# Re-division of PSUM banks 4 to 7 in the attention phase: a two-bank transpose ring and two parity-indexed banks for the value products

A Trainium2 kernel in raw Bass, reviewed for correctness before it was run.

## The reference

~~~python
import math
import jax, jax.numpy as jnp
from jax import lax
import numpy as np
D_MODEL = 1024
BATCH = 1
SEQ = 1024
DEPTH = 1
DEC_BATCH = 8
DEC_SEQ = 1
PAST_LEN = 1024
PAGE_SIZE = 128
DA_HEADS = 4
DA_QK_DIM = 64
DA_V_DIM = 2 * DA_QK_DIM
FX_HEADS = 8
FX_DIM = 64
DA_Q_COLS = DA_HEADS * 2 * DA_QK_DIM
DA_K_COLS = DA_HEADS * 2 * DA_QK_DIM
DA_V_COLS = DA_HEADS * DA_V_DIM
FX_COLS = FX_HEADS * FX_DIM
D_IN = DA_Q_COLS + DA_K_COLS + DA_V_COLS + 3 * FX_COLS + FX_HEADS
MIX_WIDTH = DA_HEADS * DA_V_DIM + FX_HEADS * FX_DIM
D_FF = 2816
CONV_W = 3
ROPE_THETA = 10000.0
Q_BLOCK = 128
NORM_EPS = 1e-6
kernel_name = "hymba_diff_fox_convffn_step"
def _rmsnorm(x, g):
    x32 = x.astype(jnp.float32)
    y = x32 * lax.rsqrt(jnp.mean(x32 * x32, axis=-1, keepdims=True) + NORM_EPS)
    return (y * g.astype(jnp.float32)).astype(x.dtype)
def _rope(x, pos):
    half = x.shape[-1] // 2
    inv = ROPE_THETA ** (-jnp.arange(half, dtype=jnp.float32) / half)
    ang = pos.astype(jnp.float32)[:, None] * inv[None, :]
    cos = jnp.cos(ang)[:, None, :]
    sin = jnp.sin(ang)[:, None, :]
    x32 = x.astype(jnp.float32)
    x1, x2 = x32[..., :half], x32[..., half:]
    return jnp.concatenate([x1 * cos - x2 * sin, x2 * cos + x1 * sin], axis=-1).astype(x.dtype)
def _project(h, w_in, b_f, pos):
    B, S, _ = h.shape
    z = h @ w_in
    o = 0
    qa = z[..., o:o + DA_Q_COLS].reshape(B, S, DA_HEADS, 2, DA_QK_DIM); o += DA_Q_COLS
    ka = z[..., o:o + DA_K_COLS].reshape(B, S, DA_HEADS, 2, DA_QK_DIM); o += DA_K_COLS
    va = z[..., o:o + DA_V_COLS].reshape(B, S, DA_HEADS, DA_V_DIM); o += DA_V_COLS
    qf = z[..., o:o + FX_COLS].reshape(B, S, FX_HEADS, FX_DIM); o += FX_COLS
    kf = z[..., o:o + FX_COLS].reshape(B, S, FX_HEADS, FX_DIM); o += FX_COLS
    vf = z[..., o:o + FX_COLS].reshape(B, S, FX_HEADS, FX_DIM); o += FX_COLS
    f_logit = z[..., o:o + FX_HEADS]
    q1 = _rope(qa[..., 0, :], pos)
    q2 = _rope(qa[..., 1, :], pos)
    ka_rot = jnp.concatenate([_rope(ka[..., 0, :], pos), _rope(ka[..., 1, :], pos)], axis=-1)
    logf = jax.nn.log_sigmoid(f_logit.astype(jnp.float32) + b_f.astype(jnp.float32))
    return q1, q2, ka_rot, va, qf, kf, vf, logf
def _causal_mask(qpos, kpos):
    return kpos[None, :] <= qpos[:, None]
def _diff_attend(q1, q2, k1, k2, v, qpos, kpos, lam):
    scale = DA_QK_DIM ** -0.5
    mask = _causal_mask(qpos, kpos)
    def probs(q, k):
        s = jnp.einsum('bqhd,bkhd->bhqk', q, k, preferred_element_type=jnp.float32) * scale
        s = jnp.where(mask, s, jnp.finfo(jnp.float32).min)
        return jax.nn.softmax(s, axis=-1)
    a = probs(q1, k1) - lam * probs(q2, k2)
    return jnp.einsum('bhqk,bkhe->bqhe', a.astype(v.dtype), v)
def _fox_attend(q, k, v, cq, ck, qpos, kpos):
    scale = FX_DIM ** -0.5
    mask = _causal_mask(qpos, kpos)
    s = jnp.einsum('bqhd,bkhd->bhqk', q, k, preferred_element_type=jnp.float32) * scale
    bias = jnp.transpose(cq, (0, 2, 1))[..., :, None] - jnp.transpose(ck, (0, 2, 1))[..., None, :]
    s = jnp.where(mask, s + bias, jnp.finfo(jnp.float32).min)
    p = jax.nn.softmax(s, axis=-1)
    return jnp.einsum('bhqk,bkhe->bqhe', p.astype(v.dtype), v)
def _prompt_attention(q1, q2, ka, va, qf, kf, vf, cf, lam):
    B, S = q1.shape[0], q1.shape[1]
    n_blocks = S // Q_BLOCK
    kpos = jnp.arange(S)
    k1, k2 = ka[..., :DA_QK_DIM], ka[..., DA_QK_DIM:]
    def block(i):
        s0 = i * Q_BLOCK
        sl = lambda a: lax.dynamic_slice_in_dim(a, s0, Q_BLOCK, axis=1)
        qpos = s0 + jnp.arange(Q_BLOCK)
        oa = _diff_attend(sl(q1), sl(q2), k1, k2, va, qpos, kpos, lam)
        of = _fox_attend(sl(qf), kf, vf, sl(cf), cf, qpos, kpos)
        return oa, of
    oa, of = lax.map(block, jnp.arange(n_blocks))
    unblock = lambda o: jnp.moveaxis(o, 0, 1).reshape(B, S, o.shape[3], o.shape[4])
    return unblock(oa), unblock(of)
def _merge(oa, of, subln_g, lam_init, w_o):
    B, S = oa.shape[0], oa.shape[1]
    oa = _rmsnorm(oa, subln_g) * (1.0 - lam_init)
    o = jnp.concatenate([oa.reshape(B, S, -1), of.reshape(B, S, -1)], axis=-1)
    return o @ w_o
def _conv_ffn(x, prev, pre_g, w_gate, w_up, conv_w, conv_b, w_down, post_g):
    h = _rmsnorm(x, pre_g)
    g = h @ w_gate
    u = h @ w_up
    S = g.shape[1]
    gp = jnp.concatenate([prev.astype(g.dtype), g], axis=1)
    c = conv_b
    for j in range(CONV_W):
        c = c + conv_w[j] * gp[:, j:j + S]
    a = jax.nn.gelu(c, approximate=True) * u
    out = a @ w_down
    return x + _rmsnorm(out, post_g), gp[:, -(CONV_W - 1):]
def setup_inputs(seed: int = 0) -> dict:
    key = jax.random.key(seed)
    ks = iter(jax.random.split(key, 40))
    f32 = jnp.float32
    nrm = lambda shape, s=1.0: jax.random.normal(next(ks), shape, f32) * s
    n_pages = PAST_LEN // PAGE_SIZE
    n_pool = (DEC_BATCH * n_pages * 5) // 4
    perm = jax.random.permutation(next(ks), n_pool)[:DEC_BATCH * n_pages]
    page_table = perm.reshape(DEC_BATCH, n_pages).astype(jnp.int32)
    return {
        "x_prompt": nrm((BATCH, SEQ, D_MODEL)),
        "x_sample": nrm((DEC_BATCH, DEC_SEQ, D_MODEL)),
        "cache_diff_k": nrm((DEPTH, n_pool, PAGE_SIZE, DA_HEADS, 2 * DA_QK_DIM)),
        "cache_diff_v": nrm((DEPTH, n_pool, PAGE_SIZE, DA_HEADS, DA_V_DIM)),
        "cache_fox_k": nrm((DEPTH, n_pool, PAGE_SIZE, FX_HEADS, FX_DIM)),
        "cache_fox_v": nrm((DEPTH, n_pool, PAGE_SIZE, FX_HEADS, FX_DIM)),
        "cache_fox_logf": jax.nn.log_sigmoid(3.0 + nrm((DEPTH, n_pool, PAGE_SIZE, FX_HEADS))),
        "state_ffn_conv": nrm((DEPTH, DEC_BATCH, CONV_W - 1, D_FF)),
        "page_table": page_table,
        "attn_pre_g": 1.0 + nrm((DEPTH, D_MODEL), 0.02),
        "w_in": nrm((DEPTH, D_MODEL, D_IN), D_MODEL ** -0.5),
        "b_f": 3.0 + nrm((DEPTH, FX_HEADS), 0.1),
        "lam_q1": nrm((DEPTH, DA_QK_DIM), 0.1),
        "lam_k1": nrm((DEPTH, DA_QK_DIM), 0.1),
        "lam_q2": nrm((DEPTH, DA_QK_DIM), 0.1),
        "lam_k2": nrm((DEPTH, DA_QK_DIM), 0.1),
        "subln_g": 1.0 + nrm((DEPTH, DA_V_DIM), 0.02),
        "w_o": nrm((DEPTH, MIX_WIDTH, D_MODEL), MIX_WIDTH ** -0.5),
        "attn_post_g": 1.0 + nrm((DEPTH, D_MODEL), 0.02),
        "ffn_pre_g": 1.0 + nrm((DEPTH, D_MODEL), 0.02),
        "w_gate": nrm((DEPTH, D_MODEL, D_FF), D_MODEL ** -0.5),
        "w_up": nrm((DEPTH, D_MODEL, D_FF), D_MODEL ** -0.5),
        "conv_w": nrm((DEPTH, CONV_W, D_FF), CONV_W ** -0.5),
        "conv_b": nrm((DEPTH, D_FF), 0.02),
        "w_down": nrm((DEPTH, D_FF, D_MODEL), D_FF ** -0.5),
        "ffn_post_g": 1.0 + nrm((DEPTH, D_MODEL), 0.02),
    }
def reference(x_prompt, x_sample, cache_diff_k, cache_diff_v, cache_fox_k, cache_fox_v,
              cache_fox_logf, state_ffn_conv, page_table, attn_pre_g, w_in, b_f,
              lam_q1, lam_k1, lam_q2, lam_k2, subln_g, w_o, attn_post_g, ffn_pre_g,
              w_gate, w_up, conv_w, conv_b, w_down, ffn_post_g):
    f32 = jnp.float32
    B, S = x_prompt.shape[0], x_prompt.shape[1]
    DB, DS = x_sample.shape[0], x_sample.shape[1]
    past_len = page_table.shape[1] * PAGE_SIZE
    pos_p = jnp.arange(S)
    pos_s = past_len + jnp.arange(DS)
    kpos_s = jnp.arange(past_len + DS)
    xp, xs = x_prompt, x_sample
    pk_a, pv_a, pk_f, pv_f, plf, pconv = [], [], [], [], [], []
    sk_a, sv_a, sk_f, sv_f, slf, sconv = [], [], [], [], [], []
    for l in range(DEPTH):
        lam_init = 0.8 - 0.6 * math.exp(-0.3 * l)
        lam = (jnp.exp(jnp.sum(lam_q1[l].astype(f32) * lam_k1[l].astype(f32)))
               - jnp.exp(jnp.sum(lam_q2[l].astype(f32) * lam_k2[l].astype(f32))) + lam_init)
        h = _rmsnorm(xp, attn_pre_g[l])
        q1, q2, ka, va, qf, kf, vf, logf = _project(h, w_in[l], b_f[l], pos_p)
        cf = jnp.cumsum(logf, axis=1)
        oa, of = _prompt_attention(q1, q2, ka, va, qf, kf, vf, cf, lam)
        xp = xp + _rmsnorm(_merge(oa, of, subln_g[l], lam_init, w_o[l]), attn_post_g[l])
        prev0 = jnp.zeros((B, CONV_W - 1, D_FF), xp.dtype)
        xp, conv_p = _conv_ffn(xp, prev0, ffn_pre_g[l], w_gate[l], w_up[l], conv_w[l],
                               conv_b[l], w_down[l], ffn_post_g[l])
        pk_a.append(ka); pv_a.append(va); pk_f.append(kf); pv_f.append(vf)
        plf.append(logf); pconv.append(conv_p)
        h = _rmsnorm(xs, attn_pre_g[l])
        q1s, q2s, kas, vas, qfs, kfs, vfs, logfs = _project(h, w_in[l], b_f[l], pos_s)
        gather = lambda c: c[l][page_table].reshape((DB, past_len) + c.shape[3:])
        ka_all = jnp.concatenate([gather(cache_diff_k).astype(kas.dtype), kas], axis=1)
        va_all = jnp.concatenate([gather(cache_diff_v).astype(vas.dtype), vas], axis=1)
        kf_all = jnp.concatenate([gather(cache_fox_k).astype(kfs.dtype), kfs], axis=1)
        vf_all = jnp.concatenate([gather(cache_fox_v).astype(vfs.dtype), vfs], axis=1)
        lf_all = jnp.concatenate([gather(cache_fox_logf).astype(f32), logfs], axis=1)
        cf_all = jnp.cumsum(lf_all, axis=1)
        oa_s = _diff_attend(q1s, q2s, ka_all[..., :DA_QK_DIM], ka_all[..., DA_QK_DIM:],
                            va_all, pos_s, kpos_s, lam)
        of_s = _fox_attend(qfs, kf_all, vf_all, cf_all[:, past_len:], cf_all, pos_s, kpos_s)
        xs = xs + _rmsnorm(_merge(oa_s, of_s, subln_g[l], lam_init, w_o[l]), attn_post_g[l])
        xs, conv_s = _conv_ffn(xs, state_ffn_conv[l], ffn_pre_g[l], w_gate[l], w_up[l],
                               conv_w[l], conv_b[l], w_down[l], ffn_post_g[l])
        sk_a.append(kas); sv_a.append(vas); sk_f.append(kfs); sv_f.append(vfs)
        slf.append(logfs); sconv.append(conv_s)
    return (xp, xs,
            jnp.stack(pk_a), jnp.stack(pv_a), jnp.stack(pk_f), jnp.stack(pv_f),
            jnp.stack(plf), jnp.stack(pconv),
            jnp.stack(sk_a), jnp.stack(sv_a), jnp.stack(sk_f), jnp.stack(sv_f),
            jnp.stack(slf), jnp.stack(sconv))
_drawn_inputs = setup_inputs
def setup_inputs(seed=0):
    import zlib
    import numpy as np
    out = dict(_drawn_inputs(seed))
    spreads = {}
    factors = {'lam_q2': 8.0,
     'subln_g': 3.59,
     'attn_post_g': 3.51,
     'ffn_pre_g': 2.781,
     'conv_b': 5.025,
     'ffn_post_g': 16.997,
     'cache_fox_logf': 2.99}
    for name, (base, spread) in spreads.items():
        noise = np.random.default_rng([zlib.crc32(name.encode()), seed]).standard_normal(out[name].shape)
        drawn = base * np.exp(spread * noise) if base else spread * noise
        out[name] = __import__('jax').numpy.asarray(drawn.astype(out[name].dtype))
    for name, factor in factors.items():
        out[name] = (out[name] * factor).astype(out[name].dtype)
    return out
~~~

## The kernel before

This version failed with a data race:

~~~text
PsumBankConflict: PSUM bank conflict (core 0): DVE READ(PS) and the earlier PE WRITE(PS) both use PSUM bank 7, partitions 0-31, and nothing orders them: the earlier instruction is PE instruction #1613 and engine DVE is only synchronized with PE instructions through #1607. Two engines may not access one 2048-byte PSUM bank within the same 32-partition quadrant at the same time, reads included and whether or not their bytes overlap (here partitions 0-127 on PE and 0-127 on DVE): the bank is one single-ported RAM per partition and the hardware does not arbitrate. On trn2 the NEFF runs to completion and NRT reports TRAINIUM_NC_ERROR_TYPE_PSUM_COLLISION (NRT_EXEC_COMPLETED_WITH_ERR, code 1004), a colliding read can return corrupted data and a colliding Activation or DVE write is mostly dropped; measured for every pairing of a PE write, an Activation read or write and a DVE read or write in one block, clean across quadrants and across banks. Order the two with a semaphore wait, or put them on different banks. (neuron-cc's scheduler fences such pairs, in a pass concourse does not run; Tile serializes the accesses to each PSUM bank.)
Prior Instruction I-7427 :  PE Matmult out=[dt.float32@PS_set+3968:[[4096, 128], [1, 128]]] in=[dt.float32@v_rows_54_5075_set+128:[[2048, 128], [1, 128]], dt.float32@a_t_58_5431_set+2176:[[6144, 128], [1, 128]]] start_tensor_calc=False stop_tensor_calc=True tile_size=(128, 128) tile_position=(0, 0)  update:S[b_pv_done]++1
[cut]
~~~

Parts that the change does not touch are left out, as marked.

~~~python
import math
from contextlib import ExitStack
import numpy as np
import concourse.bass as bass
from concourse import mybir
F32 = mybir.dt.float32
F32R = mybir.dt.float32r
BF16 = mybir.dt.bfloat16
I32 = mybir.dt.int32
ALU = mybir.AluOpType
ACT = mybir.ActivationFunctionType
AX = mybir.AxisListType.X
P = 128
D = 1024
KC = D // P
SEQ = 1024
NT = SEQ // P
DB = 8
TOK = SEQ + DB
THIRD = TOK // 3
PAGES = 8
PAST = PAGES * P
NPOOL = DB * PAGES * 5 // 4
MAPS = 8
HD = 64
GRP = MAPS * HD
FF = 2816
FC = FF // P
EPS = 1e-6
LAM_INIT = 0.8 - 0.6 * math.exp(0.0)
SCALE = HD ** -0.5
NEG = -1e37
THETA = 10000.0
LO_ROW = 32
QA, KA, QF, KF, VA, VF = range(6)
BLOCK_COL = {QA: 0, KA: 512, VA: 1024, QF: 1536, KF: 2048, VF: 2560}
ORDER = [QA, QF, KA, KF, VA, VF]
F_COL = 3072
C_ID, C_MASK, C_SUFFIX, C_ONES, C_HM, C_SELB, C_SIGN, C_ROPE, C_SELH = (
    0, 128, 256, 384, 512, 1024, 1032, 1040, 1040 + 9 * P)
C_END = C_SELH + MAPS * P
# ... lines 42 to 85 left out
HT_BYTES = 4 * KC * TOK
R_HI, R_LO = 0, HT_BYTES
R_ID = 2 * HT_BYTES + 512
R_SMALL = R_ID + 512
R_F = R_SMALL + 256
R_PT = R_F + 864
R_OS = R_SMALL + 1408
R_FREE = R_OS + 4 * D
R_LF = R_OS + 1024
R_WO = R_FREE + 4 * NT * D
R_ZS = R_FREE + 4 * (4 * KC * GRP + 6 * GRP + 6 * GRP + (NT + 1) * P + KC * P)
R_SCORES = R_ZS + 4 * (6 * GRP + 8 * GRP)
R_ROPE = R_ZS - 4 * (KC * P + (NT + 1) * P)
R_TMP = R_ROPE - 8 * GRP
def project(nc, io, place):
# ... lines 101 to 107 left out
    RAW = 3
# ... lines 109 to 116 left out
    KP = 4
    kpage = view(place.at(o, "k_page", KP * 2 * GRP), s=KP, n=2 * GRP)
    x_sb = [place.at(at, f"x{n}", D) for n, at in enumerate((o, o + 4 * D, R_TMP - 16 * GRP, R_TMP - 8 * GRP))]
    XS = len(x_sb)
# ... lines 121 to 132 left out
    sem = lambda n: io["ctx"].enter_context(nc.semaphore("a_" + n))
# ... lines 134 to 150 left out
    PS = io["PS"]
# ... lines 152 to 155 left out
    NS = NT + 1
# ... lines 157 to 169 left out
    with nc.Block() as block:
        @block.sync
        def _(sp):
# ... lines 173 to 179 left out
            sp.dma_start(g_bc[:, :], io["attn_pre_g"].to_broadcast([P, D])).then_inc(consts_in, 16)
            sp.dma_start(ident[:, :], io["consts"][:, C_ID:C_ID + P]).then_inc(consts_in, 16)
            load_x(1)
            load_x(2)
# ... lines 184 to 204 left out
            def load_page(g):
# ... lines 206 to 213 left out
                for kind, cache in enumerate((io["c_dk"], io["c_fk"])):
                    sp.dma_start(kpage[:, g % KP, kind * GRP:(kind + 1) * GRP],
                                 cache[bass.ds(page * P, P), :]).then_inc(kp_in[g % KP], 16)
            sp.wait_ge(consts_in, 64)
# ... lines 218 to 257 left out
        def _(act):
# ... lines 259 to 264 left out
            def hi_part(t):
                n = P if t < NT else DB
                for half in range(2):
# ... lines 268 to 271 left out
                    if t == NT:
                        act.wait_ge(zeroed, 2)
                        act.activation(ht_hi[:, 4 * half:4 * half + 4, SEQ:], src, ACT.Copy).then_inc(hi_done, 1)
                    act.activation(dst, src, ACT.Copy).then_inc(hi_done, 1)
            def w_split(q):
                i, pair = divmod(q, 4)
# ... lines 278 to 280 left out
                if i == 1:
                    act.wait_ge(f_prod, 1)
                act.activation(w_hi[:, i % 2, 2 * pair:2 * pair + 2, :], raw[:, q % RAW, :, :], ACT.Copy).then_inc(w_hi_done, 1)
            square(0)
            square(1)
            act.wait_ge(f_in, 32)
            act.activation(wf_hi, wf_raw, ACT.Copy).then_inc(wf_done, 1)
            for t in range(2, NS):
                square(t)
# ... lines 290 to 295 left out
            act.wait_ge(f_prod, 1)
            act.activation(ft.rearrange("p (i n) -> p i n", n=THIRD), PS[0:MAPS, 4:7, 0:THIRD], ACT.Copy).then_inc(ft_done, 1)
            pending = None
            for j, (i, t) in enumerate(steps):
# ... lines 300 to 305 left out
                if t == NT:
                    act.activation(zraw[0:DB, j % 2, :], bank[LO_ROW:LO_ROW + DB, :], ACT.Copy).then_inc(evac, 1)
                elif is_rope(i, t):
                    act.activation(zraw[:, j % 2, :], bank, ACT.Copy).then_inc(evac, 1)
                else:
                    act.wait_ge(stored[slot], 16 * ((i * NT + t) // 2))
                    act.activation(zst[:, slot, :], bank, ACT.Copy).then_inc(evac, 1)
                if pending is not None:
                    pending()
# ... lines 315 to 443 left out
        def _(pe):
            pe.wait_ge(consts_in, 64)
            for t in range(NS):
                n = P if t < NT else DB
                pe.wait_ge(xn_done, t + 1)
                for half in range(2):
                    if t >= 2:
                        pe.wait_ge(lo_done, 2 * (t - 2) + half + 1)
                    for k in range(4):
                        c = (4 * half + k) * P
                        ins = pe.transpose(PS[:, 4 + 2 * (t % 2) + half, k * n:k * n + n], xn[0:n, t % 2, c:c + P], ident[0:n, 0:n])
                    ins.then_inc(tr_done, 1)
            pe.wait_ge(lo_done, 2 * NS)
# ... lines 457 to 463 left out
            for j, (i, t) in enumerate(steps):
# ... lines 465 to 477 left out
                if j == 1:
                    pe.wait_ge(ft_done, 1)
                    for u in range(NS):
                        n = P if u < NT else DB
                        ins = pe.transpose(PS[0:n, 7, u * MAPS:(u + 1) * MAPS], ft[:, u * P:u * P + n], ident[0:MAPS, 0:MAPS])
                    ins.then_inc(f_done, 1)
VP_PLACES = ([R_FREE + 8 * GRP * s for s in range(4)]
             + [R_FREE + 4 * (4 * KC * GRP) + 8 * GRP * s for s in range(3)]
             + [8 * GRP * s for s in range(4)] + [R_WO + 4 * (4 + s) * D for s in range(4)])
VP, VP_EARLY = len(VP_PLACES), 7
def value_pages(io, place):
    slots = [place.at(at, f"v_page{s}", 2 * GRP) for s, at in enumerate(VP_PLACES)]
    if "vp_in" not in io:
        io["vp_in"] = [(io["ctx"].enter_context(io["nc"].semaphore(f"d_vp_in{s}")), 0) for s in range(VP - len(io["loads_through"]))] + io["loads_through"]
    vp_in = io["vp_in"]
    def slot(g):
        return slots[g % VP][:, :]
    def load(sp, g):
        page = sp.value_load(io["pt_sb"][0:1, g:g + 1], min_val=0, max_val=NPOOL - 1)
        for kind, cache in enumerate((io["c_dv"], io["c_fv"])):
            sp.dma_start(slot(g)[:, kind * GRP:(kind + 1) * GRP], cache[bass.ds(page * P, P), :]).then_inc(vp_in[g % VP][0], 16)
    return slot, vp_in, load
def decode_constants(io, place):
    consts = place.at(R_ROPE, "consts", C_ROPE - C_SUFFIX)
    lamv = view(place.at(R_TMP, "lam_vectors", 6 * HD), v=6, n=HD)
    if "d_consts_in" not in io:
        io["d_consts_in"] = io["ctx"].enter_context(io["nc"].semaphore("d_consts_in"))
    def load(sp):
        sp.dma_start(consts[:, :], io["consts"][:, C_SUFFIX:C_ROPE]).then_inc(io["d_consts_in"], 16)
        for n, name in enumerate(("lam_q1", "lam_k1", "lam_q2", "lam_k2")):
            sp.dma_start(lamv[:, n, :], io[name].to_broadcast([P, HD])).then_inc(io["d_consts_in"], 16)
    return consts, lamv, io["d_consts_in"], load
def attention_inputs(io, place):
    o = R_WO
    qk = view(place.at(o, "qk_rows", 2 * 2 * NT * P), s=2, a=2, t=NT, n=P); o += 16 * NT * P
    o += 16 * NT * P
    vr = view(place.at(o, "v_rows", 2 * NT * P), s=2, t=NT, n=P); o += 8 * NT * P
    probs = view(place.at(o, "probs", 6 * SEQ), s=6, n=SEQ); o += 24 * SEQ
    assert o <= R_ZS
    craw = probs[:, 2, 0:4 * P].rearrange("p (a h n) -> p a h n", a=2, h=2)
    selraw = probs[:, 3, :]
    if "b_load_in" not in io:
        io["b_load_in"] = [io["ctx"].enter_context(io["nc"].semaphore(f"b_{n}")) for n in ("load_in0", "load_in1", "consts_in")]
# ... lines 521 to 527 left out
    def load_unit(sp, u, parts=(0, 1, 2)):
        q, c, kc = io["q_dram"], u * P, u % 4 * P
        k, v = (io["o_dk"], io["o_dv"]) if u < 4 else (io["o_fk"], io["o_fv"])
        k_q_v = ((qk[:, u % 2, 0, :, :], k, kc), (qk[:, u % 2, 1, :, :], q, c), (vr[:, u % 2, :, :], v, kc))
        for dst, src, at in [k_q_v[n] for n in parts]:
            sp.dma_start(dst, src[:, at:at + P].rearrange("(t p) c -> p t c", p=P)).then_inc(load_in[u % 2], 16)
    return qk, vr, probs, craw, selraw, load_in, consts_in, load_constants, load_unit
def decode(nc, io, place):
    ident = place.at(R_ID, "ident", P)
    zs = view(place.at(R_ZS, "z_sample", 6 * GRP), g=6, n=GRP)
    scores = place.at(R_SCORES, "scores", 2 * DB * PAGES * MAPS)
# ... lines 539 to 562 left out
    PS = io["PS"]
    DOUT, FB, MT, MC, NM, LC, OD, OF = (PS[:, n, :] for n in (0, 1, 2, 3, 4, 5, 6, 7))
    mx, mxc, l_r, coef, lam = (cols[:, n:n + 1] for n in range(5))
    lsum = cols[:, 6:8]
    sem = lambda n: io["ctx"].enter_context(nc.semaphore("d_" + n))
# ... lines 568 to 570 left out
    v_used = sem("v_used")
    diag8 = ident[0:DB, 0:DB].rearrange("p (k b m) -> p k b m", k=1, m=1).to_broadcast([DB, 2, DB, MAPS])
    with nc.Block() as block:
        @block.sync
# ... lines 575 to 590 left out
        def _(act):
# ... lines 592 to 599 left out
            for b in range(DB):
                act.activation(epad[:, 1, b * PAGES:(b + 1) * PAGES, b * MAPS:(b + 1) * MAPS], sc5[:, 1, b, :, :], ACT.Copy).then_inc(padded, 1)
        @block.vector
        def _(dve):
# ... lines 604 to 637 left out
            step(dve.tensor_tensor(mx, mx, MC[:, 0:1], ALU.max))
            step(dve.tensor_scalar(diag[:, :], ident[:, :], mx, -1.0, ALU.mult, ALU.mult))
            assert count[0] == io["D_DIAG"]
            dve.wait_ge(nm_done, 1)
# ... lines 642 to 669 left out
        def _(pe):
# ... lines 671 to 680 left out
            pe.wait_ge(v_step, io["D_M1"])
            pe.transpose(MT[:, 0:P], m1[:, :], ident[:, :]).then_inc(mt_done, 1)
            pe.matmul(MC[:, 0:1], npad[0:DB, :], ones[0:DB, 0:1], start=True, stop=True).then_inc(mt_done, 1)
            pe.wait_ge(v_step, io["D_DIAG"])
# ... lines 685 to 703 left out
def output_weights(place):
    parts = (("wo_raw", R_WO, F32), ("wo_hi", R_WO + 4 * KC * D, F32R), ("wo_lo", R_WO, F32R))
    return [view(place.at(at, name, KC * D, dt), k=KC, n=D) for name, at, dt in parts]
def attend(nc, io, place):
    ident = place.at(R_ID, "ident", P)
    small = place.at(R_SMALL, "small", 64)
    neg_lam = small[:, 50:51]
    f_sb = place.at(R_F, "f_tmp", 3 * (NT + 1) * MAPS)
    o = 0
    kt = view(place.at(o, "k_t", 2 * SEQ), s=2, n=SEQ); o += 8 * SEQ
    qt = view(place.at(o, "q_t", 2 * SEQ), s=2, n=SEQ); o += 8 * SEQ
    at = view(place.at(o, "a_t", 3 * 2 * SEQ), s=3, m=2, k=NT, q=P); o += 24 * SEQ
    asum = view(place.at(o, "a_sum", 2 * SEQ), s=2, n=SEQ); o += 8 * SEQ
    ot = view(place.at(o, "o_transposed", 2 * P), s=2, q=P); o += 8 * P
    assert o <= R_ID
    o = R_FREE
    o_all = view(place.at(o, "o_all", NT * D), t=NT, n=D); o += 4 * NT * D
    assert o == R_WO
    qk_rows, vr, probs, craw, selraw, load_in, consts_in, _, load_unit = attention_inputs(io, place)
    o += 40 * NT * P + 24 * SEQ
    wo_raw = output_weights(place)[0]
# ... lines 725 to 731 left out
    PS = io["PS"]
    sem = lambda n: io["ctx"].enter_context(nc.semaphore("b_" + n))
    consts_done, ones_done, lft_done, cb_step = map(sem, ["consts_done", "ones_done", "lft_done", "cb_step"])
    t_done, act_evac, dve_evac, wo_in = map(sem, ["t_done", "act_evac", "dve_evac", "wo_in"])
    qk_done = [sem("qk_done0"), sem("qk_done1")]
    max_done, exp_done, l_step, a_ready, pv_done, pv_copy, back_done, o_done = map(
        sem, ["max_done", "exp_done", "l_step", "a_ready", "pv_done", "pv_copy", "back_done", "o_done"])
    UNITS = 8
    NJ = UNITS * NT
# ... lines 741 to 743 left out
    PREP = (("k", 0), ("k", 1), ("q", 0), ("q", 1))
    blocks_of = lambda t: [(c, min(4, t + 1 - c)) for c in range(0, t + 1, 4)]
    def prep_at(J):
        u, n = unit(J) + 1, tile(J) - 4
        return (u,) + PREP[n] if n >= 0 and u < UNITS else None
    turns = [(None, u, kind, half) for u, (kind, half) in ((0, p) for p in PREP)]
    for J in range(NJ + 2):
        if J < NJ and prep_at(J):
            turns.append((None,) + prep_at(J))
        if J >= 2:
            turns += [(J - 2, m, c, nblk) for m in range(1 + fox(J - 2)) for c, nblk in blocks_of(tile(J - 2))]
    on_act = [(b[2] == "q") if b[0] is None else b[1] == 0 for b in turns]
    act_count, dve_count = [0], [0]
    for x in on_act:
        act_count.append(act_count[-1] + x)
        dve_count.append(dve_count[-1] + (not x))
    t_end = [1 + max(n for n, b in enumerate(turns) if b[0] == J) for J in range(NJ)]
    p_end = [1 + max(n for n, b in enumerate(turns) if b[0] is None and b[1] == u) for u in range(UNITS)]
# ... lines 762 to 768 left out
    def s_psum(J, m):
        n = (tile(J) + 1) * P
        w = tile(J) // 4 + 1
        first = s_bank[J] + m * w
        return PS[:, first:first + w, :].rearrange("p b c -> p (b c)")[:, 0:n]
    with nc.Block() as block:
        @block.sync
        def _(sp):
            for u in range(2, UNITS):
                sp.wait_ge(t_done, p_end[u - 2])
                sp.wait_ge(pv_done, NT * (u - 1))
                load_unit(sp, u)
            for s in (1, 0):
                if s == 0:
                    sp.wait_ge(t_done, p_end[UNITS - 1])
                sp.dma_start(wo_raw[:, 4 * s:4 * s + 4, :], io["w_o"].rearrange("(k p) n -> p k n", p=P)[:, 4 * s:4 * s + 4, :]).then_inc(wo_in, 16)
            sp.wait_ge(wo_in, 32)
        @block.gpsimd
        def _(pool):
            pool.memset(cb[:, :].bitcast(F32), 0.0).then_inc(ones_done, 1)
            pool.memset(ones, 1.0).then_inc(ones_done, 1)
        def evacuate(eng, copy, done, n):
            J = turns[n][0]
            eng.wait_ge(t_done, n + 1)
            if J is None:
                _, u, kind, half = turns[n]
                if u >= 2:
                    for m in range(2):
                        eng.wait_ge(qk_done[m], NT * (u - 1))
                copy((kt, qt)[kind == "q"][:, u % 2, half * 512:half * 512 + 512], PS[:, 4 + n % 3, :]).then_inc(done, 1)
            else:
                _, m, c, nblk = turns[n]
                if J >= 3:
                    eng.wait_ge(pv_done, J - 2)
                copy(at[:, J % 3, m, c:c + nblk, :], PS[:, 4 + n % 3, 0:nblk * P].rearrange("p (k q) -> p k q", q=P)).then_inc(done, 1)
        @block.scalar
        def _(act):
            b = 0
            act.wait_ge(consts_in, 80)
            act.activation(cid[:, :, :, :], craw, ACT.Copy).then_inc(consts_done, 1)
            act.activation(selh[:, :, :], selraw.rearrange("p (h n) -> p h n", n=P), ACT.Copy).then_inc(consts_done, 1)
            def turned(to):
                nonlocal b
                while b < to:
                    if on_act[b]:
                        kind = turns[b][2]
                        evacuate(act, lambda dst, src: act.activation(dst, src, ACT.Copy, scale=SCALE if kind == "q" else 1.0), act_evac, b)
                    b += 1
            turned(len(PREP))
            for J in range(NJ + 4):
                if J < NJ:
                    for m in range(2):
                        act.wait_ge(max_done, 2 * J + m + 1)
                        if J >= 3 and not fox(J - 3):
                            act.wait_ge(a_ready, J - 2)
                        elif J >= 3:
                            act.wait_ge(t_done, t_end[J - 3])
                        act.activation(probs[:, 2 * (J % 3) + m, 0:(tile(J) + 1) * P], s_psum(J, m),
                                       ACT.Exp, bias=stat[:, J % 8, m:m + 1], accum_out=stat[:, J % 8, 2 + m:3 + m]).then_inc(exp_done, 1)
                if 2 <= J < NJ + 2:
                    turned(t_end[J - 2])
                if 3 <= J < NJ + 3 and fox(J - 3):
                    K = J - 3
                    act.wait_ge(pv_done, K + 1)
                    if K >= 4 * NT + 2:
                        act.wait_ge(back_done, K - 4 * NT - 1)
                    act.activation(ot[:, K % 2, :], PS[:, 7, K % 2 * P:(K % 2 + 1) * P], ACT.Copy).then_inc(pv_copy, 1)
        @block.vector
        def _(dve):
            b = 0
            steps = [0, 0]
            def step(n, s, ins):
                ins.then_inc(s, 1)
                steps[n] += 1
                dve.wait_ge(s, steps[n])
            dve.wait_ge(lft_done, 1)
            step(0, cb_step, dve.tensor_copy(lft, PS[0:MAPS, 0:2, :].rearrange("p b c -> p (b c)")))
            dve.wait_ge(ones_done, 2)
            step(0, cb_step, dve.tensor_tensor_scan(csum, ones, lft, 0.0, ALU.mult, ALU.add))
            step(0, cb_step, dve.tensor_scalar(csum, csum, -1.0, None, ALU.mult))
            for m in range(2):
                hi = cb[m * HD:m * HD + MAPS, :]
                step(0, cb_step, dve.tensor_copy(hi, csum))
            for m in range(2):
                lo = cb[m * HD + LO_ROW:m * HD + LO_ROW + MAPS, :]
                step(0, cb_step, dve.tensor_tensor(lo, csum, cb[0:MAPS, :].bitcast(F32), ALU.subtract))
            def turned(to):
                nonlocal b
                while b < to:
                    if not on_act[b]:
                        evacuate(dve, dve.tensor_copy, dve_evac, b)
                    b += 1
            def maxima(J):
                for m in range(2):
                    dve.wait_ge(qk_done[m], J + 1)
                    if J >= 4:
                        dve.wait_ge(exp_done, 2 * (J - 3))
                    dve.tensor_reduce(stat[:, J % 8, m:m + 1], s_psum(J, m), AX, ALU.max, negate=True).then_inc(max_done, 1)
            def weights(J):
                st = stat[:, J % 8, :]
                n = (tile(J) + 1) * P
                dve.wait_ge(exp_done, 2 * J + 2)
                if fox(J):
                    dve.reciprocal(st[:, 4:6], st[:, 2:4]).then_inc(l_step, 1)
                    steps[1] += 1
                    return
                step(1, l_step, dve.reciprocal(st[:, 4:6], st[:, 2:4]))
                step(1, l_step, dve.scalar_tensor_tensor(st[:, 6:7], st[:, 2:3], neg_lam, st[:, 5:6], ALU.mult, ALU.mult))
                if J >= 2:
                    dve.wait_ge(t_done, t_end[J - 2])
                p0 = 2 * (J % 3)
                dve.scalar_tensor_tensor(asum[:, J % 2, 0:n], probs[:, p0 + 1, 0:n], st[:, 6:7], probs[:, p0, 0:n],
                                         ALU.mult, ALU.add).then_inc(a_ready, 1)
            def rows_out(J):
                u, t = unit(J), tile(J)
                src = PS[:, 7, (2 + J % 2) * P:(3 + J % 2) * P]
                dst, l_r = o_all[:, t, u * P:(u + 1) * P], stat[:, J % 8, 4:6]
                if fox(J):
                    dve.wait_ge(back_done, J - 4 * NT + 1)
                    dve.wait_ge(l_step, l_count[J])
                    dve.tensor_tensor(dst.rearrange("p (m c) -> p m c", m=2), src.rearrange("p (m c) -> p m c", m=2),
                                      l_r.rearrange("p (m c) -> p m c", c=1).to_broadcast([P, 2, HD]), ALU.mult).then_inc(o_done, 1)
                else:
                    dve.wait_ge(pv_done, J + 1)
                    dve.tensor_scalar(dst, src, l_r[:, 0:1], None, ALU.mult).then_inc(o_done, 1)
            l_count = [2 * J + 2 if not fox(J) else 8 * NT + J - 4 * NT + 1 for J in range(NJ)]
            turned(len(PREP))
            for J in range(NJ + 4):
                late = J < NJ and tile(J) >= 4
                if late:
                    weights(J - 1)
                if J < NJ:
                    maxima(J)
                if 1 <= J <= NJ and not late:
                    weights(J - 1)
                if J >= 4:
                    rows_out(J - 4)
                if 2 <= J < NJ + 2:
                    turned(t_end[J - 2])
        @block.tensor
        def _(pe):
            b = 0
            for t in range(NT):
                ins = pe.transpose(PS[0:MAPS, t // 4, t % 4 * P:t % 4 * P + P], f_sb[:, t * MAPS:(t + 1) * MAPS], ident[:, :])
            ins.then_inc(lft_done, 1)
            pe.wait_ge(consts_done, 2)
            def bank():
                if b >= 3:
                    if on_act[b - 3]:
                        pe.wait_ge(act_evac, act_count[b - 2])
                    else:
                        pe.wait_ge(dve_evac, dve_count[b - 2])
                return PS[:, 4 + b % 3, :]
            def prep(u, kind, half):
                nonlocal b
                if (kind, half) == PREP[0]:
                    pe.wait_ge(load_in[u % 2], 16 * 3 * (u // 2 + 1))
                dst = bank()
                for c in range(4):
                    ins = pe.transpose(dst[:, c * P:(c + 1) * P], qk_rows[:, u % 2, (kind == "q") + 0, 4 * half + c, :], ident[:, :])
                ins.then_inc(t_done, 1)
                b += 1
            def scores(J):
                u, t = unit(J), tile(J)
                if t == 0:
                    pe.wait_ge(act_evac, act_count[p_end[u]])
                    pe.wait_ge(dve_evac, dve_count[p_end[u]])
                if s_free[J]:
                    pe.wait_ge(exp_done, 2 * s_free[J])
                elif J == 0:
                    pe.wait_ge(cb_step, 7)
                halves = range(t // 4 + 1)
                width = lambda h: min(512, (t + 1) * P - h * 512)
                last = width(halves[-1])
                half_rows = [slice(0, HD), slice(HD, P)]
                for h in halves:
                    for m, r in enumerate(half_rows):
                        pe.matmul(s_psum(J, m)[:, h * 512:h * 512 + width(h)], qt[r, u % 2, t * P:(t + 1) * P],
                                  kt[r, u % 2, h * 512:h * 512 + width(h)], start=True, stop=False, skip_group_check=True)
                if fox(J):
                    for h in halves:
                        for m, r in enumerate(half_rows):
                            pe.matmul(s_psum(J, m)[:, h * 512:h * 512 + width(h)], selh[r, 2 * (u - 4) + m, :],
                                      cb[r, h * 512:h * 512 + width(h)], start=False, stop=False, skip_group_check=True)
                for h in range(2):
                    for m, r in enumerate(half_rows):
                        ins = pe.matmul(s_psum(J, m)[:, t * P:(t + 1) * P], cid[r, 0, h, :], cid[r, 1, h, :],
                                        start=False, stop=h == 1, skip_group_check=True)
                        if h:
                            ins.then_inc(qk_done[m], 1)
            def turn(J):
                nonlocal b
                t = tile(J)
                if fox(J):
                    pe.wait_ge(exp_done, 2 * J + 2)
                else:
                    pe.wait_ge(a_ready, J + 1)
                for m in range(1 + fox(J)):
                    src = probs[:, 2 * (J % 3) + m, :] if fox(J) else asum[:, J % 2, :]
                    for c, nblk in blocks_of(t):
                        dst = bank()
                        for k in range(nblk):
                            ins = pe.transpose(dst[:, k * P:(k + 1) * P], src[:, (c + k) * P:(c + k + 1) * P], ident[:, :])
                        ins.then_inc(t_done, 1)
                        b += 1
            def pv(J):
                u, t = unit(J), tile(J)
                pe.wait_ge(act_evac, act_count[t_end[J]])
                pe.wait_ge(dve_evac, dve_count[t_end[J]])
                if fox(J):
                    if J >= 4 * NT + 2:
                        pe.wait_ge(pv_copy, J - 4 * NT - 1)
                    for k in range(t + 1):
                        for m in range(2):
                            c = slice(m * HD, (m + 1) * HD)
                            ins = pe.matmul(PS[c, 7, J % 2 * P:(J % 2 + 1) * P], vr[:, u % 2, k, c], at[:, J % 3, m, k, :],
                                            start=k == 0, stop=k == t, skip_group_check=True)
                else:
                    if J >= 2:
                        pe.wait_ge(o_done, J - 1)
                    for k in range(t + 1):
                        ins = pe.matmul(PS[:, 7, (2 + J % 2) * P:(3 + J % 2) * P], at[:, J % 3, 0, k, :], vr[:, u % 2, k, :],
                                        start=k == 0, stop=k == t)
                ins.then_inc(pv_done, 1)
            def turn_back(J):
                K = J - 4 * NT
                pe.wait_ge(pv_copy, K + 1)
                pe.wait_ge(o_done, J - 1)
                pe.transpose(PS[:, 7, (2 + J % 2) * P:(3 + J % 2) * P], ot[:, J % 2, :], ident[:, :]).then_inc(back_done, 1)
            for p in PREP:
                prep(0, *p)
            for J in range(NJ + 4):
                if J < NJ:
                    scores(J)
                    if prep_at(J):
                        prep(*prep_at(J))
                if 3 <= J < NJ + 3:
                    pv(J - 3)
                if 2 <= J < NJ + 2:
                    turn(J - 2)
                if J >= 4 and fox(J - 4):
                    turn_back(J - 4)
WR = 3
GATE_BANKS, UP_BANKS = (2, 3, 4), (0, 1, 5)
def ffn_product(pe, PS, bank, w_hi, w_lo, ht_hi, ht_lo, slot, i):
    for k in range(KC):
        for n, (w, a) in enumerate(((w_hi, ht_hi), (w_hi, ht_lo), (w_lo, ht_hi))):
            ins = pe.matmul(PS[:, bank, 0:THIRD], w[:, slot, k, :], a[:, k, i * THIRD:(i + 1) * THIRD],
                            start=(k == 0 and n == 0), stop=(k == KC - 1 and n == 2))
    return ins
def ffn_weights(io, place):
    o = R_FREE
    raw = view(place.at(o, "wgu_raw", 2 * KC * P), s=2, k=KC, n=P); o += 8 * KC * P
    w_hi = view(place.at(o, "wgu_hi", WR * KC * P, F32R), s=WR, k=KC, n=P); o += 4 * WR * KC * P
    w_lo = view(place.at(o, "wgu_lo", WR * KC * P, F32R), s=WR, k=KC, n=P); o += 4 * WR * KC * P
    assert o <= R_WO
    if "gu" not in io:
        io["gu"] = [io["ctx"].enter_context(io["nc"].semaphore("e_" + n)) for n in ("raw_in0", "raw_in1", "gu_hi", "gu_lo")]
# ... lines 1027 to 1030 left out
    def split_hi(act, q):
        act.wait_ge(raw_in[q % 2], 16 * (q // 2 + 1))
        act.activation(w_hi[:, q % WR, :, :], raw[:, q % 2, :, :], ACT.Copy).then_inc(gu_hi, 1)
    def split_lo(pool, q):
        pool.wait_ge(gu_hi, q + 1)
        pool.tensor_tensor(w_lo[:, q % WR, :, :], raw[:, q % 2, :, :], w_hi[:, q % WR, :, :].bitcast(F32), ALU.subtract).then_inc(gu_lo, 1)
    return w_hi, w_lo, gu_lo, load, split_hi, split_lo
def merge(nc, io, place):
    ident = place.at(R_ID, "ident", P)
    ht_hi = view(place.at(R_HI, "ht_hi", KC * TOK, F32R), k=KC, t=TOK)
    ht_lo = view(place.at(R_LO, "ht_lo", KC * TOK, F32R), k=KC, t=TOK)
# ... lines 1042 to 1055 left out
    PS = io["PS"]
    sem = lambda n: io["ctx"].enter_context(nc.semaphore("c_" + n))
# ... lines 1058 to 1064 left out
    NS = NT + 1
# ... lines 1066 to 1077 left out
    A, Y, X = 0, 16, 20
    with nc.Block() as block:
# ... lines 1080 to 1101 left out
        def _(pool):
            n_step = 0
            def rstd(t, cs, width, done):
                nonlocal n_step
                n = rows(t)
                pool.tensor_scalar(st[0:n, 1, cs], st[0:n, 0, cs], 1.0 / width, EPS, ALU.mult, ALU.add).then_inc(pool_step, 1)
                n_step += 1
                pool.wait_ge(pool_step, n_step)
                pool.tensor_tensor(st[0:n, 2, cs], st[0:n, 1, cs], st[0:n, 3, cs], ALU.pow).then_inc(done, 1)
            pool.memset(st[:, 3, :], -0.5).then_inc(zeroed, 1)
            pool.wait_ge(zeroed, 1)
# ... lines 1113 to 1127 left out
        def _(act):
            b = 0
            def hi(t):
                nonlocal b
                n = rows(t)
                for half in range(2):
                    act.wait_ge(t_done, b + 1)
                    src = PS[:, 4 + b % 4, 0:4 * n].rearrange("p (k n) -> p k n", n=n)
                    act.activation(ht_hi[:, 4 * half:4 * half + 4, t * P:t * P + n], src, ACT.Copy).then_inc(t_hi, 1)
                    b += 1
            def a_squares(v):
# ... lines 1139 to 1148 left out
            for k in range(KC):
                act.activation(w_hi[:, k, :], w_raw[:, k, :], ACT.Copy).then_inc(w_hi_done, 1)
                if k == 1:
                    hi(0)
# ... lines 1153 to 1234 left out
        def _(pe):
            b = 0
            def turn(t, src):
                nonlocal b
                n = rows(t)
                for half in range(2):
                    if b >= 4:
                        pe.wait_ge(t_lo, b - 3)
                    for k in range(4):
                        c = (4 * half + k) * P
                        ins = pe.transpose(PS[:, 4 + b % 4, k * n:k * n + n], src[:, c:c + P], ident[0:n, 0:n])
                    ins.then_inc(t_done, 1)
                    b += 1
# ... lines 1248 to 1277 left out
def ffn(nc, io, place):
    ident = place.at(R_ID, "ident", P)
    ht_hi = view(place.at(R_HI, "ht_hi", KC * TOK, F32R), k=KC, t=TOK)
    ht_lo = view(place.at(R_LO, "ht_lo", KC * TOK, F32R), k=KC, t=TOK)
# ... lines 1282 to 1290 left out
    GW = TOK + 8
    gb = view(place.at(o, "gate", 2 * GW), s=2, t=GW); o += 8 * GW
    cbuf = view(place.at(o, "conv", 2 * TOK), s=2, t=TOK); o += 8 * TOK
    NR = 2 * DB + 4
# ... lines 1295 to 1303 left out
    OS = 4
# ... lines 1305 to 1309 left out
    PS = io["PS"]
    sem = lambda n: io["ctx"].enter_context(nc.semaphore("e_" + n))
# ... lines 1312 to 1315 left out
    def wd_parts(g):
        return (wd_hi, wd_lo) if g < NG - 1 else (wd_last_hi, wd_last_lo)
    rows_ready, cst_t, cst_done, zeroed, wdh, wdl = map(sem, ["rows_ready", "cst_t", "cst_done", "zeroed", "wdh", "wdl"])
    gate_done, up_done, g_evac, c_init, conv_step, conv_done, gelu_done, mul_done, a_hi_done, a_lo_done, tail_done = map(
# ... lines 1320 to 1324 left out
    NG = FC // 2
    NS = NT + 1
    PER = 3 * KC
# ... lines 1328 to 1330 left out
    EARLY = sum(third_of(t) < 2 for t in range(NS))
    FIRST = sum(third_of(t) < 1 for t in range(NS))
# ... lines 1333 to 1337 left out
    def down_halves(f):
        return [] if f < 2 else [2 * (f - 2), 2 * (f - 2) + 1]
    with nc.Block() as block:
        @block.sync
# ... lines 1342 to 1409 left out
        def _(act):
# ... lines 1411 to 1415 left out
            for f in range(FC + 2):
                if 2 * f + 2 < 2 * FC:
                    hi_unit(2 * f + 2)
                if f < FC:
# ... lines 1420 to 1425 left out
                    for i in range(3):
                        act.activation(gb[:, f % 2, 2 + i * THIRD:2 + (i + 1) * THIRD], PS[:, GATE_BANKS[i], 0:THIRD], ACT.Copy).then_inc(g_evac, 1)
                if 2 * f + 3 < 2 * FC:
                    hi_unit(2 * f + 3)
                for q in down_halves(f):
# ... lines 1431 to 1433 left out
                    elif q >= 4:
                        act.wait_ge(down_done, PER * (q // 4))
                    act.activation(wd_parts(q // 4)[0][:, q // 2 % 2, q % 2 * 512:q % 2 * 512 + 512], wd_raw[:, q % 2, :], ACT.Copy).then_inc(wdh, 1)
                if f >= FC:
                    continue
# ... lines 1439 to 1446 left out
                if f >= 4:
                    act.wait_ge(down_done, PER * (f // 2 - 1))
                act.activation(a_hi[:, f % 4, :], cbuf[:, f % 2, :], ACT.Copy).then_inc(a_hi_done, 1)
            for n in range(6):
                w = min(4, FC - 4 * n) * P
                act.wait_ge(tt_done, n + 1)
                act.activation(tail_rows[0:DB + 2, 4 * n * P:4 * n * P + w], PS[0:DB + 2, 4 + n % 2, 0:w], ACT.Copy).then_inc(tt_copy, 1)
            for t in range(NS):
                n = rows(t)
# ... lines 1456 to 1512 left out
        def _(pe):
# ... lines 1514 to 1524 left out
            def turn(t):
# ... lines 1526 to 1535 left out
                for d in range(KC):
                    ins = pe.transpose(PS[0:rows(t), 2 * (t % OS) + d // 4, d % 4 * P:(d % 4 + 1) * P], acc[:, d, t * P:t * P + rows(t)], ident[:, :])
                ins.then_inc(t_done, 1)
            def down(g):
# ... lines 1540 to 1558 left out
            for g in range(NG):
                for q in range(4 * g, 4 * g + 4):
                    unit(q)
                    if q == 0:
                        pe.wait_ge(rows_ready, 48)
                        for f in range(FC):
                            ins = pe.transpose(PS[:, 6, f * NR:(f + 1) * NR], rows_in[0:NR, f * P:(f + 1) * P], ident[0:NR, 0:NR])
                        ins.then_inc(cst_t, 1)
                if g:
# ... lines 1568 to 1571 left out
            for n in range(6):
                if n >= 2:
                    pe.wait_ge(tt_copy, n - 1)
                for f in range(4 * n, min(4 * n + 4, FC)):
                    ins = pe.transpose(PS[0:DB + 2, 4 + n % 2, f % 4 * P:(f % 4 + 1) * P], tails[:, f, :], ident[:, :])
                ins.then_inc(tt_done, 1)
            down(NG - 1)
            for t in range(FIRST, NS):
                turn(t)
_SHAPES = {
# ... lines 1582 to 1589 left out
_OUTS = [("y", (1, SEQ, D)), ("ys", (DB, 1, D)), ("o_dk", (1, 1, SEQ, 4, P)), ("o_dv", (1, 1, SEQ, 4, P)),
# ... lines 1591 to 1594 left out
_FLAT = {"y": (SEQ, D), "ys": (DB, D), "o_dk": (SEQ, GRP), "o_dv": (SEQ, GRP), "o_fk": (SEQ, GRP),
         "o_fv": (SEQ, GRP), "o_flf": (SEQ, MAPS), "o_conv": (2, FF), "o_sdk": (DB, GRP), "o_sdv": (DB, GRP),
         "o_sfk": (DB, GRP), "o_sfv": (DB, GRP), "o_sflf": (DB, MAPS), "o_sconv": (DB, 2, FF)}
_ALIAS = {"x": "x_prompt", "xs": "x_sample", "c_dk": "cache_diff_k", "c_dv": "cache_diff_v",
          "c_fk": "cache_fox_k", "c_fv": "cache_fox_v", "c_lf": "cache_fox_logf"}
def build(nc, io):
    with ExitStack() as ctx:
        io["ctx"], io["nc"] = ctx, nc
        place = Place(nc, 16544)
        io["PS"] = ctx.enter_context(nc.psum_tensor("PS", [P, 8, 512], F32))
        io["pt_sb"] = nc.alloc_sbuf_tensor_at("pt_sb", [1, DB * PAGES], I32, offset=place.base + R_PT)
        io["q_dram"] = nc.dram_tensor("q_dram", (SEQ, 2 * GRP), F32).ap()
        io["qs_dram"] = nc.dram_tensor("qs_dram", (DB, 2 * GRP), F32).ap()
        io["x2_dram"] = nc.dram_tensor("x2_dram", (TOK, D), F32).ap()
# ... lines 1609 to 1611 left out
PHASES = [project, decode, attend, merge, ffn]
def kernel(**inputs):
# ... lines 1614 to 1617 left out
    for name, shape in _SHAPES.items():
        a = np.ascontiguousarray(inputs[name]).reshape(shape)
        arrays[f"in_{name}"] = a
        io[name] = nc.dram_tensor(f"in_{name}", a.shape, mybir.dt.from_np(a.dtype), kind="ExternalInput").ap()
    consts = shape_constants()
    arrays["in_consts"] = consts
    io["consts"] = nc.dram_tensor("in_consts", consts.shape, F32, kind="ExternalInput").ap()
    for short, name in _ALIAS.items():
        io[short] = io[name]
    for name, _ in _OUTS:
        io[name] = nc.dram_tensor(f"out_{name}", _FLAT[name], F32, kind="ExternalOutput").ap()
# ... lines 1629 to 1632 left out
~~~

## The change

The value product and its readers shared bank 7 for every tile, so the DVE could read one tile's result while the PE wrote the next. The change gives even and odd tiles their own banks, 6 and 7. Columns 0 to 127 hold the fox product, and columns 128 to 255 hold the diff product or the fox result turned back. Bank 6 comes out of the transpose ring, which now rotates over banks 4 and 5 and waits on the evacuation two turns back. Reuse of a product bank is guarded by one wait on `o_done` at the head of `pv`.

~~~diff
--- before.py
+++ after.py
@@ -794,14 +794,14 @@
                 _, u, kind, half = turns[n]
                 if u >= 2:
                     for m in range(2):
                         eng.wait_ge(qk_done[m], NT * (u - 1))
-                copy((kt, qt)[kind == "q"][:, u % 2, half * 512:half * 512 + 512], PS[:, 4 + n % 3, :]).then_inc(done, 1)
+                copy((kt, qt)[kind == "q"][:, u % 2, half * 512:half * 512 + 512], PS[:, 4 + n % 2, :]).then_inc(done, 1)
             else:
                 _, m, c, nblk = turns[n]
                 if J >= 3:
                     eng.wait_ge(pv_done, J - 2)
-                copy(at[:, J % 3, m, c:c + nblk, :], PS[:, 4 + n % 3, 0:nblk * P].rearrange("p (k q) -> p k q", q=P)).then_inc(done, 1)
+                copy(at[:, J % 3, m, c:c + nblk, :], PS[:, 4 + n % 2, 0:nblk * P].rearrange("p (k q) -> p k q", q=P)).then_inc(done, 1)
         @block.scalar
         def _(act):
             b = 0
             act.wait_ge(consts_in, 80)
@@ -831,9 +831,9 @@
                     K = J - 3
                     act.wait_ge(pv_done, K + 1)
                     if K >= 4 * NT + 2:
                         act.wait_ge(back_done, K - 4 * NT - 1)
-                    act.activation(ot[:, K % 2, :], PS[:, 7, K % 2 * P:(K % 2 + 1) * P], ACT.Copy).then_inc(pv_copy, 1)
+                    act.activation(ot[:, K % 2, :], PS[:, 6 + K % 2, 0:P], ACT.Copy).then_inc(pv_copy, 1)
         @block.vector
         def _(dve):
             b = 0
             steps = [0, 0]
@@ -880,9 +880,9 @@
                 dve.scalar_tensor_tensor(asum[:, J % 2, 0:n], probs[:, p0 + 1, 0:n], st[:, 6:7], probs[:, p0, 0:n],
                                          ALU.mult, ALU.add).then_inc(a_ready, 1)
             def rows_out(J):
                 u, t = unit(J), tile(J)
-                src = PS[:, 7, (2 + J % 2) * P:(3 + J % 2) * P]
+                src = PS[:, 6 + J % 2, P:2 * P]
                 dst, l_r = o_all[:, t, u * P:(u + 1) * P], stat[:, J % 8, 4:6]
                 if fox(J):
                     dve.wait_ge(back_done, J - 4 * NT + 1)
                     dve.wait_ge(l_step, l_count[J])
@@ -912,14 +912,14 @@
                 ins = pe.transpose(PS[0:MAPS, t // 4, t % 4 * P:t % 4 * P + P], f_sb[:, t * MAPS:(t + 1) * MAPS], ident[:, :])
             ins.then_inc(lft_done, 1)
             pe.wait_ge(consts_done, 2)
             def bank():
-                if b >= 3:
-                    if on_act[b - 3]:
-                        pe.wait_ge(act_evac, act_count[b - 2])
+                if b >= 2:
+                    if on_act[b - 2]:
+                        pe.wait_ge(act_evac, act_count[b - 1])
                     else:
-                        pe.wait_ge(dve_evac, dve_count[b - 2])
-                return PS[:, 4 + b % 3, :]
+                        pe.wait_ge(dve_evac, dve_count[b - 1])
+                return PS[:, 4 + b % 2, :]
             def prep(u, kind, half):
                 nonlocal b
                 if (kind, half) == PREP[0]:
                     pe.wait_ge(load_in[u % 2], 16 * 3 * (u // 2 + 1))
@@ -974,28 +974,25 @@
             def pv(J):
                 u, t = unit(J), tile(J)
                 pe.wait_ge(act_evac, act_count[t_end[J]])
                 pe.wait_ge(dve_evac, dve_count[t_end[J]])
+                if J >= 2:
+                    pe.wait_ge(o_done, J - 1)
                 if fox(J):
-                    if J >= 4 * NT + 2:
-                        pe.wait_ge(pv_copy, J - 4 * NT - 1)
                     for k in range(t + 1):
                         for m in range(2):
                             c = slice(m * HD, (m + 1) * HD)
-                            ins = pe.matmul(PS[c, 7, J % 2 * P:(J % 2 + 1) * P], vr[:, u % 2, k, c], at[:, J % 3, m, k, :],
+                            ins = pe.matmul(PS[c, 6 + J % 2, 0:P], vr[:, u % 2, k, c], at[:, J % 3, m, k, :],
                                             start=k == 0, stop=k == t, skip_group_check=True)
                 else:
-                    if J >= 2:
-                        pe.wait_ge(o_done, J - 1)
                     for k in range(t + 1):
-                        ins = pe.matmul(PS[:, 7, (2 + J % 2) * P:(3 + J % 2) * P], at[:, J % 3, 0, k, :], vr[:, u % 2, k, :],
+                        ins = pe.matmul(PS[:, 6 + J % 2, P:2 * P], at[:, J % 3, 0, k, :], vr[:, u % 2, k, :],
                                         start=k == 0, stop=k == t)
                 ins.then_inc(pv_done, 1)
             def turn_back(J):
                 K = J - 4 * NT
                 pe.wait_ge(pv_copy, K + 1)
-                pe.wait_ge(o_done, J - 1)
-                pe.transpose(PS[:, 7, (2 + J % 2) * P:(3 + J % 2) * P], ot[:, J % 2, :], ident[:, :]).then_inc(back_done, 1)
+                pe.transpose(PS[:, 6 + J % 2, P:2 * P], ot[:, J % 2, :], ident[:, :]).then_inc(back_done, 1)
             for p in PREP:
                 prep(0, *p)
             for J in range(NJ + 4):
                 if J < NJ:
~~~

## The check

The check is the build for the chip, then a run in the instruction-level simulator with its race detector on. The run must end, and the outputs must be finite and agree with the reference within bounds. The ways it can end:

A. it passes
B. a data race: two accesses to the same memory (SBUF, PSUM or DRAM) that nothing orders, a PSUM bank conflict among them
C. a semaphore race: a wait that different increments can meet, or an increment or clear that is not ordered with a wait and can change what the wait sees
D. deadlock or hang: instructions wait on each other for ever, whether the build finds the cycle, the simulator stops, or the run times out
E. NaN or inf turns up in an output or on the way
F. wrong values: finite, but they differ from the reference by more than the check allows
G. a read of memory that was never written or still holds another tile's data, or an access out of bounds
H. the build refuses the kernel: no space, an operand or instruction that the hardware rules do not allow, or a check of the builder such as low-precision accumulation
I. the chip stops the program with an error

## The review, before the run

The hidden definitions are read as `unit = J // NT`, `tile = J % NT` and fox for J ≥ 32. This matches `l_count`, `K = J - 4 * NT` and `prep_at`.

**Banks 6 and 7.** `pv(J)` writes bank `6 + J % 2`. Its previous user is tile J-2. The wait `pe.wait_ge(o_done, J - 1)` means `rows_out` has finished for tiles 0 to J-2.
- For diff tiles this orders the DVE read before the new write. `rows_out` itself waits `pv_done, J + 1`. The reported conflict, `pv(1)` against `rows_out(0)`, now falls on different banks.
- For fox tiles the chain `rows_out(J-2)` → `back_done` → `turn_back` → `pv_copy` also covers the ACT read, so dropping the `pv_copy` wait is safe.
- `turn_back` writes after `pv_copy` of the same tile. The diff-to-fox crossing, `pv(32)` and `pv(33)`, has the same guard. No race found.

**Banks 4 and 5.** `bank()` waits on turn b-2 with `act_count[b - 1]` or `dve_count[b - 1]`. These prefix counts include turn b-2, so the threshold is right. Both evacuation paths use `n % 2`, matching the writer. No bank conflict found.

**Progress of the ring of two.** This place deserves the least trust, because a shorter ring makes the PE wait for evacuations belonging to its own trip.

PE order in trip J is `scores(J)`, `prep`, `pv(J-3)`, `turn(J-2)`, `turn_back(J-4)`. DVE order is `maxima(J)`, `rows_out(J-4)`, then `turned(t_end[J-2])`. On the DVE, trip J's own evacuations therefore come after `rows_out(J-4)`. For fox that call waits on `back_done`, which the PE raises last in the same trip.

Diff trips: a trip with a "k" prep has only one further turn (tiles 2 and 3 have one block), so it never waits on that prep in the same trip. At tiles 6 and 7 the second block waits on a "q" prep, which ACT evacuates without needing anything later from the PE. `rows_out` needs only `pv(J-4)`, issued one trip earlier. Safe.

Trips 34 and 35: each has two fox turns, and each waits on a turn of the previous trip. DVE runs `rows_out(30)` and `rows_out(31)`, both diff. Safe.

Trip 36: unit 4, tile 4, so `prep_at` gives `(5, "k", 0)`. Call its index p.
- The trip's turns are p (DVE, since "k" is not on ACT), p+1 (tile 34, m=0, ACT) and p+2 (tile 34, m=1, DVE).
- Turn p+2 calls `bank()` with b-2 = p and executes `pe.wait_ge(dve_evac, dve_count[b - 1])`. It needs p evacuated by the DVE.
- Since p equals `t_end[33]`, the DVE's trip 35 call `turned(t_end[33])` stops just before it. Turn p is evacuated only by `turned(t_end[34])` in trip 36.
- Before that, the DVE runs `rows_out(32)`. Tile 32 is fox, so it executes `dve.wait_ge(back_done, J - 4 * NT + 1)`, that is `back_done ≥ 1`.
- The first `back_done` comes from `turn_back(32)`, which the PE issues in trip 36 after `turn(34)`.

So PE waits for DVE and DVE waits for PE. ACT cannot break the cycle: it evacuates only p+1 and then waits for later work. With the ring of three, p+2 waited on p-1, from the previous trip, so the cycle did not exist. Issuing `turn_back` before `turn`, or evacuating before `rows_out` on the DVE, would remove it.

**Other checks.** `ot` is guarded by `back_done`. `at` reuse waits `pv_done, J - 2`. `probs` and `stat` are untouched. Shapes of `PS[:, 6 + J % 2, P:2 * P]` match their old forms, and every product starts with `start=k == 0`. Numerics are unchanged.

Chances: A 3%, B 4%, C 1%, D 89%, E 0.5%, F 1%, G 0.5%, H 0.5%, I 0.5%.

Forecast: D.

## The result

The version deadlocked.

~~~text
DeadlockException: Deadlock detected!
simulate(): machine quiescent with 40 timeline(s) still parked — deadlock:
  core 0 I-5467: parked on SemWait { wait: SyncWait { sync_type: semaphore, id: 177, ant_name: Some("b_pv_done"), wait_mode: sem_ge_imm, wait_value: Some(40), wait_reg: None }, receive_overhead_ns: 0 }
  core 0 I-5891: parked on SemWait { wait: SyncWait { sync_type: semaphore, id: 173, ant_name: Some("b_max_done"), wait_mode: sem_ge_imm, wait_value: Some(75), wait_reg: None }, receive_overhead_ns: 4 }
  core 0 I-6866: parked on SemWait { wait: SyncWait { sync_type: semaphore, id: 179, ant_name: Some("b_back_done"), wait_mode: sem_ge_imm, wait_value: Some(1), wait_reg: None }, receive_overhead_ns: 11 }
  core 0 I-8267: parked on DeviceAcquire { device: Engine { engine: PE, component: WAIT_STAGE }, role: OTHER, parts: DeviceParts { mask: 65535, mode: 0 } }
  core 0 I-8267: parked on SemWait { wait: SyncWait { sync_type: semaphore, id: 169, ant_name: Some("b_dve_evac"), wait_mode: sem_ge_imm, wait_value: Some(13), wait_reg: None }, receive_overhead_ns: 29 }
  core 0 I-8268: parked on DeviceAcquire { device: Engine { engine: PE, component: WAIT_STAGE }, role: OTHER, parts: DeviceParts { mask: 65535, mode: 0 } }
  core 0 I-8269: parked on DeviceAcquire { device: Engine { engine: PE, component: WAIT_STAGE }, role: OTHER, parts: DeviceParts { mask: 65535, mode: 0 } }
  core 0 I-8271: parked on DeviceAcquire { device: Engine { engine: PE, component: WAIT_STAGE }, role: OTHER, parts: DeviceParts { mask: 65535, mode: 0 } }
  core 0 I-8273: parked on DeviceAcquire { device: Engine { engine: PE, component: WAIT_STAGE }, role: OTHER, parts: DeviceParts { mask: 65535, mode: 0 } }
  core 0 I-8274: parked on DeviceAcquire { device: Engine { engine: PE, component: WAIT_STAGE }, role: OTHER, parts: DeviceParts { mask: 65535, mode: 0 } }
  core 0 I-8275: parked on DeviceAcquire { device: Engine { engine: PE, component: WAIT_STAGE }, role: OTHER, parts: DeviceParts { mask: 65535, mode: 0 } }
  core 0 I-8276: parked on DeviceAcquire { device: Engine { engine: PE, component: WAIT_STAGE }, role: OTHER, parts: DeviceParts { mask: 65535, mode: 0 } }
  core 0 I-8282: parked on DeviceAcquire { dev
~~~

## The repair

A later version passed the same check. Against the failing version:

~~~diff
--- before.py
+++ after.py
@@ -995,22 +995,22 @@
             for p in PREP:
                 prep(0, *p)
             for J in range(NJ + 4):
                 if J < NJ:
                     scores(J)
                     if prep_at(J):
                         prep(*prep_at(J))
                 if 3 <= J < NJ + 3:
                     pv(J - 3)
+                if J >= 4 and fox(J - 4):
+                    turn_back(J - 4)
                 if 2 <= J < NJ + 2:
                     turn(J - 2)
-                if J >= 4 and fox(J - 4):
-                    turn_back(J - 4)
 WR = 3
 GATE_BANKS, UP_BANKS = (2, 3, 4), (0, 1, 5)
 def ffn_product(pe, PS, bank, w_hi, w_lo, ht_hi, ht_lo, slot, i):
     for k in range(KC):
         for n, (w, a) in enumerate(((w_hi, ht_hi), (w_hi, ht_lo), (w_lo, ht_hi))):
             ins = pe.matmul(PS[:, bank, 0:THIRD], w[:, slot, k, :], a[:, k, i * THIRD:(i + 1) * THIRD],
                             start=(k == 0 and n == 0), stop=(k == KC - 1 and n == 2))
     return ins
 def ffn_weights(io, place):
~~~

## Why

The fault is a cyclic wait between PE and DVE. It comes from shortening the transpose ring to two banks while the order of calls in the PE loop stayed as it was. With `unit = J // NT` and `tile = J % NT` (definitions left out, but the tool's numbers fit), it closes in loop trip J = 36.

Take the code order first.

- PE in trip 36: `scores(36)`, `prep(5, "k", 0)`, `pv(33)`, `turn(34)`, then `turn_back(32)`.
- DVE in trip 36: `weights(35)` and `maxima(36)`, then `rows_out(32)`, then `turned(t_end[34])`.

Let p be the index of the prep turn. Tile 34 is fox and has tile number 2, so it adds one block per map: p+1 (m = 0) and p+2 (m = 1). By `on_act`, "k" preps and m = 1 blocks belong to the DVE, while p+1 belongs to ACT.

**PE side.** At p+2, `bank()` looks at turn p and runs `pe.wait_ge(dve_evac, dve_count[b - 1])`. The value can be counted.

- The opening preps give 2 DVE turns, and the preps of units 1 to 4 give 8. Every diff block has m = 0 and goes to ACT.
- The m = 1 blocks of tiles 32 and 33 give 2 more.
- Turn p is therefore the 13th, and the tool shows PE parked on `b_dve_evac` for 13.

**DVE side.** The trip 35 call `turned(t_end[33])` stops just before p, so p is evacuated only by the last call of trip 36. Ahead of that call stands `rows_out(32)`, with `dve.wait_ge(back_done, J - 4 * NT + 1)`, which is 1. The tool shows `b_back_done` parked on 1. The first increment comes from `turn_back(32)`, which stands behind `turn(34)` on PE.

So DVE waits for an instruction queued behind PE's wait, and PE waits for one queued behind DVE's wait.

The other parked engines follow from this. ACT waits on `b_max_done` for 75, which is `2 * J + m + 1` at J = 37, m = 0, and `maxima(37)` lies past the stuck DVE call. The sync engine waits on `b_pv_done` for 40, the wait before `load_unit` of unit 6. The printed `WAIT_STAGE` entries name PE, for I-8267 and instructions after it, and read as the queue behind that wait.

**The repair.** It moves two lines: `if J >= 4 and fox(J - 4):` and `turn_back(J - 4)` now come before `turn(J - 2)`. In trip 36 `turn_back(32)` waits only for `pv_copy` 1. ACT raises that in trip 35, after `pv(32)`, which PE issues in trip 35. `turn_back(32)` now stands ahead of the `bank()` calls of `turn(34)`, so `back_done` can reach 1, `rows_out(32)` proceeds, and DVE evacuates p.

This removes the cycle and does not hide it: no wait was dropped or weakened. The move is also safe for the banks. `turn_back(J - 4)` writes bank `6 + J % 2`, `pv(J - 3)` uses the other parity, and the turns use banks 4 and 5. The later version passed the same check.

The split of banks 6 and 7, the `o_done` wait in `pv` and the removed `pv_copy` wait are not in the cycle and stayed as they were. The ring of two also stayed.

**Not settled.** By the same arithmetic trips 37, 44, 45, 52 and 53 would close the same cycle, since each pairs a "k" prep with a two-turn fox tile. In the failing run PE and DVE never reached them. By the code, a ring of three makes p+2 wait on p-1 from the previous trip, but the earlier version stopped on its bank conflict, so that is not run. Evacuating before `rows_out` on DVE is another possible cure, not run.

## On a chip

The chip would hang too: the two waits are ordinary semaphore waits in the PE and DVE streams, and neither can be met. The Trainium skill's "Debugging Trainium Hangs" lists an unsatisfiable set of semaphore waits as a cause of kernel hangs, and such a run ends in the execute timeout; no chip run is shown.

## The review in hindsight

The review forecast D and named the cycle at the right trip. What decided it was setting the PE and DVE call orders of one trip side by side and asking, for each turn, whether turn b-2 belonged to the same trip and which engine evacuated it.

That test cleared the diff trips and trips 34 and 35. It stopped at trip 36, where "p equals `t_end[33]`" puts the evacuation after `rows_out(32)`. The printed waits on `b_dve_evac` for 13 and `b_back_done` for 1 are the two waits it quoted. Its first suggested cure, "Issuing `turn_back` before `turn`", is the repair that passed.

Two small gaps remain. It did not work out the value 13, although `dve_count` allowed it. Its sentence that with the ring of three "the cycle did not exist" rests on the code alone, because the earlier version never ran that far. Neither affects the forecast.

## What to carry to other kernels

When a ring of buffers is shortened, list for each loop trip which slot a producer takes and whether its previous holder was filled in the same trip. Look at the same-trip holders first, but in either case the engine that empties the slot must be able to do it without anything the producer issues behind its own wait for that slot. Write the call orders of both engines side by side and follow every wait ahead of the emptying step. Include the trips where optional work such as a prefetch joins the regular work, because here the first 36 trips got through and the first fox trip with a "k" prep did not.
